# Re-pacing of the first modulation loads and re-interleaving of the head units with clock-keeping matmuls and activation work

A Trainium2 kernel in raw Bass, reviewed for correctness before it was run.

## The reference

~~~python
import math
import jax, jax.numpy as jnp
from jax import lax
import numpy as np
D_MODEL = 1024
BATCH = 1
SEQ = 256
DEPTH = 2
N_MIXERS = 2
N_EVEN = (DEPTH + 1) // 2
N_ODD = DEPTH // 2
N_MOD = 6
POOL_WINDOWS = (2, 4, 8, 16)
N_POOL_GROUPS = len(POOL_WINDOWS)
POOL_GROUP_DIM = D_MODEL // N_POOL_GROUPS
N_HEADS = 8
HEAD_DIM = D_MODEL // (2 * N_HEADS)
V_HEAD_DIM = 2 * HEAD_DIM
LAMBDA_VEC_INIT_STD = 0.1
N_BUCKETS = 32
MAX_DISTANCE = 128
Q_BLOCK = 128
D_FF = ((8 * D_MODEL // 3 + 255) // 256) * 256
N_EXPERTS = 8
TOP_K = 2
D_FF_EXPERT = 7 * D_MODEL // 2
EPS = 1e-6
kernel_name = "hybrid_pool_diffattn_moe_trunk"
def rms_norm(x, g):
    xf = x.astype(jnp.float32)
    y = xf * lax.rsqrt(jnp.mean(xf * xf, axis=-1, keepdims=True) + EPS)
    return (y * g.astype(jnp.float32)).astype(x.dtype)
def pool_mixer(h, w_grp, scale):
    B, S, D = h.shape
    hf = h.reshape(B, S, N_POOL_GROUPS, POOL_GROUP_DIM).astype(jnp.float32)
    cs = jnp.cumsum(hf, axis=1)
    count = jnp.arange(1, S + 1, dtype=jnp.float32)
    outs = []
    for g, w in enumerate(POOL_WINDOWS):
        csg = cs[:, :, g]
        lag = jnp.pad(csg, ((0, 0), (w, 0), (0, 0)))[:, :S]
        mean = (csg - lag) / jnp.minimum(count, float(w))[None, :, None]
        outs.append(mean - hf[:, :, g])
    pooled = jnp.stack(outs, axis=2).astype(h.dtype)
    mixed = jnp.einsum('bsgc,gce->bsge', pooled, w_grp)
    return mixed.reshape(B, S, D) * scale
def rel_bucket(q_pos, k_pos):
    n = jnp.maximum(q_pos[:, None] - k_pos[None, :], 0)
    max_exact = N_BUCKETS // 2
    nf = jnp.maximum(n, 1).astype(jnp.float32)
    large = max_exact + (jnp.log(nf / max_exact) / math.log(MAX_DISTANCE / max_exact)
                         * (N_BUCKETS - max_exact)).astype(jnp.int32)
    large = jnp.minimum(large, N_BUCKETS - 1)
    return jnp.where(n < max_exact, n, large)
def diff_attention(h, w_qkv, w_o, subln_g, lam_vecs, rel_bias, lambda_init):
    B, S, D = h.shape
    q, k, v = jnp.split(h @ w_qkv, 3, axis=-1)
    q = q.reshape(B, S, N_HEADS, 2, HEAD_DIM) * (HEAD_DIM ** -0.5)
    k = k.reshape(B, S, N_HEADS, 2, HEAD_DIM)
    v = v.reshape(B, S, N_HEADS, V_HEAD_DIM)
    lv = lam_vecs.astype(jnp.float32)
    lam = jnp.exp(jnp.sum(lv[0] * lv[1])) - jnp.exp(jnp.sum(lv[2] * lv[3])) + lambda_init
    n_blk = S // Q_BLOCK
    q_blocks = q.reshape(B, n_blk, Q_BLOCK, N_HEADS, 2, HEAD_DIM).transpose(1, 0, 2, 3, 4, 5)
    k_pos = jnp.arange(S)
    def attend(args):
        q_blk, blk = args
        q_pos = blk * Q_BLOCK + jnp.arange(Q_BLOCK)
        bias = rel_bias[rel_bucket(q_pos, k_pos)].astype(jnp.float32).transpose(2, 0, 1)
        s = jnp.einsum('bqhcd,bkhcd->bhcqk', q_blk, k).astype(jnp.float32) + bias[None, :, None]
        s = jnp.where(k_pos[None, :] <= q_pos[:, None], s, -jnp.inf)
        p = jax.nn.softmax(s, axis=-1)
        a = p[:, :, 0] - lam * p[:, :, 1]
        return jnp.einsum('bhqk,bkhe->bqhe', a.astype(v.dtype), v)
    o = lax.map(attend, (q_blocks, jnp.arange(n_blk)))
    o = o.transpose(1, 0, 2, 3, 4).reshape(B, S, N_HEADS, V_HEAD_DIM)
    o = rms_norm(o, subln_g) * (1.0 - lambda_init)
    return o.reshape(B, S, D) @ w_o
def swiglu(t, w_gu, w_down):
    g, u = jnp.split(t @ w_gu, 2, axis=-1)
    return (jax.nn.silu(g) * u) @ w_down
def moe_swiglu(h, w_router, w_gu, w_down):
    B, S, D = h.shape
    t = h.reshape(-1, D)
    logits = (t @ w_router).astype(jnp.float32)
    top_val, top_idx = lax.top_k(logits, TOP_K)
    top_w = jax.nn.softmax(top_val, axis=-1)
    gates = jnp.sum(jax.nn.one_hot(top_idx, N_EXPERTS, dtype=jnp.float32) * top_w[..., None], axis=1)
    out = jnp.zeros_like(t)
    for e in range(N_EXPERTS):
        out = out + gates[:, e:e + 1].astype(t.dtype) * swiglu(t, w_gu[e], w_down[e])
    return out.reshape(B, S, D)
def setup_inputs(seed: int = 0) -> dict:
    key = jax.random.key(seed)
    ks = jax.random.split(key, 17)
    f32 = jnp.float32
    D = D_MODEL
    nrm = lambda k, shape, fan_in: jax.random.normal(k, shape, f32) * (fan_in ** -0.5)
    return {
        "x": jax.random.normal(ks[0], (BATCH, SEQ, D), f32),
        "c": jax.random.normal(ks[1], (BATCH, D), f32),
        "w_mod": nrm(ks[2], (DEPTH, D, N_MOD * D), D) * 0.5,
        "b_mod": 0.01 * jax.random.normal(ks[3], (DEPTH, N_MOD * D), f32),
        "norm_g": 1.0 + 0.05 * jax.random.normal(ks[4], (DEPTH, 4, D), f32),
        "pool_w": nrm(ks[5], (N_EVEN, N_POOL_GROUPS, POOL_GROUP_DIM, POOL_GROUP_DIM), POOL_GROUP_DIM),
        "pool_scale": 1.0 + 0.1 * jax.random.normal(ks[6], (N_EVEN, D), f32),
        "w_qkv": nrm(ks[7], (N_ODD, D, 3 * D), D),
        "w_o": nrm(ks[8], (N_ODD, D, D), D),
        "subln_g": 1.0 + 0.05 * jax.random.normal(ks[9], (N_ODD, V_HEAD_DIM), f32),
        "lambda_vecs": LAMBDA_VEC_INIT_STD * jax.random.normal(ks[10], (N_ODD, 4, HEAD_DIM), f32),
        "rel_bias": 0.5 * jax.random.normal(ks[11], (N_BUCKETS, N_HEADS), f32),
        "ffn_w_gu": nrm(ks[12], (N_EVEN, D, 2 * D_FF), D),
        "ffn_w_down": nrm(ks[13], (N_EVEN, D_FF, D), D_FF),
        "w_router": nrm(ks[14], (N_ODD, D, N_EXPERTS), D),
        "moe_w_gu": nrm(ks[15], (N_ODD, N_EXPERTS, D, 2 * D_FF_EXPERT), D),
        "moe_w_down": nrm(ks[16], (N_ODD, N_EXPERTS, D_FF_EXPERT, D), D_FF_EXPERT),
    }
def reference(x, c, w_mod, b_mod, norm_g, pool_w, pool_scale, w_qkv, w_o, subln_g,
              lambda_vecs, rel_bias, ffn_w_gu, ffn_w_down, w_router, moe_w_gu, moe_w_down):
    mod_all = jnp.einsum('bd,lde->lbe', jax.nn.silu(c), w_mod) + b_mod[:, None]
    for i in range(DEPTH):
        j = i // 2
        shift1, scale1, gate1, shift2, scale2, gate2 = jnp.split(mod_all[i], N_MOD, axis=-1)
        h = rms_norm(x, norm_g[i, 0]) * (1.0 + scale1[:, None]) + shift1[:, None]
        if i % N_MIXERS == 0:
            y = pool_mixer(h, pool_w[j], pool_scale[j])
        else:
            lambda_init = 0.8 - 0.6 * math.exp(-0.3 * i)
            y = diff_attention(h, w_qkv[j], w_o[j], subln_g[j], lambda_vecs[j], rel_bias, lambda_init)
        x = x + gate1[:, None] * rms_norm(y, norm_g[i, 1])
        h = rms_norm(x, norm_g[i, 2]) * (1.0 + scale2[:, None]) + shift2[:, None]
        if i % 2 == 0:
            y = swiglu(h, ffn_w_gu[j], ffn_w_down[j])
        else:
            y = moe_swiglu(h, w_router[j], moe_w_gu[j], moe_w_down[j])
        x = x + gate2[:, None] * rms_norm(y, norm_g[i, 3])
    return x
_drawn_inputs = setup_inputs
def setup_inputs(seed=0):
    import zlib
    import numpy as np
    out = dict(_drawn_inputs(seed))
    spreads = {}
    factors = {}
    for name, (base, spread) in spreads.items():
        noise = np.random.default_rng([zlib.crc32(name.encode()), seed]).standard_normal(out[name].shape)
        drawn = base * np.exp(spread * noise) if base else spread * noise
        out[name] = __import__('jax').numpy.asarray(drawn.astype(out[name].dtype))
    for name, factor in factors.items():
        out[name] = (out[name] * factor).astype(out[name].dtype)
    return out
~~~

## The kernel before

This version passed the check below.

Parts that the change does not touch are left out, as marked.

~~~python
import math
from contextlib import ExitStack
import numpy as np
import concourse.bass as bass
from concourse import mybir
from concourse.alu_op_type import AluOpType as ALU
ACT = mybir.ActivationFunctionType
AX_X = mybir.AxisListType.X
F32 = mybir.dt.float32
F32R = mybir.dt.float32r
BF16 = mybir.dt.bfloat16
I32 = mybir.dt.int32
U32 = mybir.dt.uint32
P = 128
D = 1024
S = 256
T = S // P
KC = D // P
EPS = 1e-6
N_MOD = 6
WINDOWS = (2, 4, 8, 16)
NH = 8
HD = 64
N_BUCKETS = 32
MAX_DISTANCE = 128
FF = 2816
NE = 8
FE = 3584
LAMBDA_INIT = 0.8 - 0.6 * math.exp(-0.3 * 1)
NEG = -3.0e38
RAW = 6
SPL = 3
UNIT = 2048
FC = 256
NCF = FF // FC
FCE = 1792
NCE = FE // FCE
UNIT_E = FCE
RING = 16
HEAD_ORDER = (1, 0, 4, 3)
HEAD = [(g, pair) for g in (1, 0, 2, 4, 3) for pair in range(4)]
HEAD_BANK = {1: 1, 0: 0, 4: 0, 3: 1}
WIDE = 6
def summed(r):
    return sum(g != 2 for g, _ in HEAD[:r + 1])
FFN_MODS = [[], [(1, 0, 0), (1, 0, 1)], [(1, 0, 2), (1, 0, 3)], [(1, 1, 0), (1, 1, 1)], [(1, 1, 2), (1, 1, 3)],
            [(0, 5, 0), (0, 5, 1)], [(0, 5, 2), (0, 5, 3)], [(1, 2, 0), (1, 2, 1)], [(1, 2, 2), (1, 2, 3), (1, 3, 0)],
            [(1, 3, 1), (1, 3, 2), (1, 3, 3)]]
QKV_MODS = [[], [(1, 4, 0), (1, 4, 1)], [(1, 4, 2), (1, 4, 3)], [(1, 5, 0), (1, 5, 1)], [(1, 5, 2), (1, 5, 3)], []]
QKV_ORDER = (4, 0, 1, 2, 3, 5)
R_FFN, Q_FFN = len(HEAD), 0
# ... lines 52 to 55 left out
HT_PARTS = KC
EDGE = max(WINDOWS)
MIX_ORDER = (1, 0)
BAND = P + EDGE
# ... lines 60 to 65 left out
FFN_STEPS, R_LAST_DOWN, Q_LAST_DOWN, N_QKV_MODS = ffn_steps()
R_QKV, Q_QKV = R_LAST_DOWN + 1, Q_LAST_DOWN + 1
R_GROUP = [R_QKV + 2 * g + sum(len(m) for m in QKV_MODS[:g]) for g in range(6)]
R_WO, Q_WO = R_GROUP[5] + 2, Q_QKV + 12
R_MOE, Q_MOE = R_WO + 4, Q_WO + 4
PRE = 16
STEP = 24
EXPERT_UNITS = STEP * NCE
CAP = 96
ROUNDS = 3
GROUPS = CAP // 32
BLOCKS = FCE // P
PIECES = UNIT_E // 256
QUARTER = FCE // 4
assert EXPERT_UNITS % RING == 0 and CAP % 32 == 0
ROW = [[0, 1, 2, 3, 4, 5], [6, 0, 1, 2, 3, 4]]
ROW_ORDER = [[2, 5], [3, 2, 4, 5]]
ROW_BANK = [[None, None, 2, None, None, 2], [None, None, 0, 2, 6, 6]]
ROW_GAIN = {2: 1, 4: 2, 5: 3}
# ... lines 85 to 87 left out
IN_HALVES = [6, 7, 8, 12, 13, 14, 15]
Y2, X3 = (10, 12), (11, 13)
SCATTER_BANK = ((2, 3, 4, 5), (0, 1, 6, 7))
def row_rank(l, g):
    return sum(len(order) for order in ROW_ORDER[:l]) + ROW_ORDER[l].index(g) + 1
def done_rank(l, g):
    return sum((b % 3 == 0) == (g % 3 == 0)
               for a in range(l + 1) for b in ROW_ORDER[a] if row_rank(a, b) <= row_rank(l, g))
# ... lines 96 to 126 left out
def build_trunk(nc, x, c, w_mod, b_mod, norm_g, pool_w, pool_scale, w_qkv, w_o, subln_g, lambda_vecs,
                rel_bias, ffn_w_gu, ffn_w_down, w_router, moe_w_gu, moe_w_down,
                consts_in, pool_in, onehot_in, out):
    bias_dram = nc.dram_tensor("bias_by_distance", (NH, S + P), F32, kind="Internal").ap()
    bias_rows = nc.dram_tensor("bias_by_query", (P, NH, S + P), F32, kind="Internal").ap()
    h_dram = nc.dram_tensor("expert_input", (S, D), F32, kind="Internal").ap()
    choice_dram = [nc.dram_tensor(f"choice{i}", (P, 2 * T), F32, kind="Internal").ap() for i in range(ROUNDS)]
    acc_dram = [nc.dram_tensor(f"expert_sum{i}", (S + P, D), F32, kind="Internal").ap() for i in range(ROUNDS)]
    with ExitStack() as ctx:
        def sb(name, shape, dt=F32):
            return ctx.enter_context(nc.sbuf_tensor(name, shape, dt))
        def sem(name):
            return ctx.enter_context(nc.semaphore(name))
        def early(name, shape, dt=F32):
            return before_experts.enter_context(nc.sbuf_tensor(name, shape, dt))
        sb("pad0", [P, 32])
        raw = sb("raw", [P, RAW, UNIT])
        with ExitStack() as at_first:
            ring_w = at_first.enter_context(nc.sbuf_tensor("ring_w", [P, 2 * SPL, UNIT], F32))
# ... lines 146 to 149 left out
        with ExitStack() as at_first:
            turned_in = at_first.enter_context(nc.sbuf_tensor("turned_in", [P, D], F32))
            turned_act = at_first.enter_context(nc.sbuf_tensor("turned_act", [P, 2, GROUPS * QUARTER], F32))
        thi = sb("thi", [P, UNIT], F32R)
        tlo = sb("tlo", [P, UNIT], F32R)
        with ExitStack() as at_first:
            act_in = at_first.enter_context(nc.sbuf_tensor("act_in", [P, GROUPS * QUARTER], F32))
# ... lines 157 to 260 left out
        ps = ctx.enter_context(nc.psum_tensor("ps", [P, 8, 512], F32))
        def bank(b, n=512):
            return ps[:, b, 0:n]
        VALUE_BANK = (5, 5, 5, 5, 5, 6, 7, 5)
        def head_row(g):
            i = HEAD_ORDER.index(g)
            return rows[:, 3, 256 * i:256 * i + 256]
        def head_slot(r):
            i = r - RAW
            if 0 <= i < WIDE:
                return ring_w[:, i, :], slot_loaded[i], 32
            return raw[:, r % RAW, :], raw_loaded[r % RAW], raw_loads(r)
# ... lines 273 to 296 left out
        unit_used = sem("unit_used")
        x_loaded = sem("x_loaded")
        c_loaded = sem("c_loaded")
        consts_loaded = sem("consts_loaded")
# ... lines 301 to 329 left out
        row_ps = sem("row_ps")
        row_done = sem("row_done")
        shift_done = sem("shift_done")
        gated = sem("gated")
# ... lines 334 to 351 left out
        ht32_ready = sem("ht32_ready")
        x_done = sem("x_done")
        link_s = sem("vector_link")
        dist_ps = sem("dist_ps")
# ... lines 356 to 406 left out
        choice_ready = sem("choice_ready")
        choice_moved = sem("choice_moved")
        y_two = sem("y_two")
        g_ps = sem("g_ps")
        g_hi = sem("g_hi")
        g_lo = sem("g_lo")
        g_turned = sem("g_turned")
        e_sg = sem("e_sg")
        e_act = sem("e_act")
        e_turned = sem("e_turned")
        y_ps = sem("y_ps")
        y_left = sem("y_left")
        y_right = sem("y_right")
        out_ready = sem("out_ready")
        stored_half = sem("stored_half")
        scat_ps = sem("scat_ps")
        scat_done = sem("scat_done")
        sum_done = sem("sum_done")
        stored = sem("stored")
        ring_loaded = [raw_loaded[(R_MOE + i) % RAW] for i in range(RAW)] + slot_loaded
        def loads_at(m):
            i = m % RING
            return 16 * (m // RING + 1) + (raw_loads(R_MOE + i) - 32 if i < RAW else 32 * (i < RAW + WIDE))
        block = ctx.enter_context(nc.Block())
        @block.sync
        def _(sp):
            def load(r, rounds, halves):
                if 3 <= r < RAW + WIDE:
                    _, landed, n = head_slot(r - 3)
                    sp.wait_ge(landed, n)
                if RAW + WIDE <= r < R_FFN + RAW:
                    u = r - RAW - WIDE if r < 2 * RAW + WIDE else r - RAW
                    if HEAD[u][0] == 2:
                        sp.wait_ge(gate_done, u + 1 - summed(u))
                    else:
                        sp.wait_ge(head_done, summed(u))
                if r >= R_FFN + RAW:
                    sp.wait_ge(unit_done, finished(r - RAW))
                dst, landed, _ = head_slot(r)
                for view, src in halves(dst):
                    sp.dma_start(view, src).then_inc(landed, 16)
            def mod_unit(l, g, pair):
                def halves(dst):
                    for kk in range(2):
                        yield (dst[:, kk * D:(kk + 1) * D],
                               w_mod[l].rearrange("(p k) f -> p k f", k=KC)[:, pair * 2 + kk, g * D:(g + 1) * D])
                return halves
            def gu_unit(w, width, chunk, kh):
                def halves(dst):
                    v = dst.rearrange("p (k g j) -> p k g j", k=4, g=2)
                    src = w.rearrange("(k p) f -> p k f", p=P)
                    for g in range(2):
                        yield v[:, :, g, :], src[:, kh * 4:kh * 4 + 4, bass.ds(chunk * FC + g * width, FC)]
                return halves
            def down_unit(w, chunk):
                def halves(dst):
                    for j in range(2):
                        yield dst[:, j * D:(j + 1) * D], w[bass.ds((chunk * 2 + j) * P, P), :]
                return halves
            def col_unit(w, col, kh):
                def halves(dst):
                    v = dst.rearrange("p (k j) -> p k j", k=4)
                    src = w.rearrange("(k p) f -> p k f", p=P)
                    for i in range(2):
                        yield v[:, 2 * i:2 * i + 2, :], src[:, kh * 4 + 2 * i:kh * 4 + 2 * i + 2, col:col + 512]
                return halves
            sp.dma_start(silu_c[:, :], c.rearrange("a (p k) -> (a p) k", k=KC)).then_inc(c_loaded, 16)
            sp.dma_start(xs[:, :, :], x[0].rearrange("(t p) d -> p t d", p=P)).then_inc(x_loaded, 16)
            for r, (g, pair) in enumerate(HEAD):
                load(r, 0, mod_unit(0, g, pair))
                if r == 0:
                    sp.dma_start(pool_band, pool_in.rearrange("p (g s) -> p g s", g=4)).then_inc(pool_loaded[0], 16)
                if r == 3:
                    sp.dma_start(poolw, pool_w[0].rearrange("g (c p) e -> p g c e", p=P)).then_inc(pool_loaded[1], 16)
            w_gu, w_dn = ffn_w_gu[0], ffn_w_down[0]
            load(R_FFN, 0, gu_unit(w_gu, FF, 0, 0))
            load(R_FFN + 1, 0, gu_unit(w_gu, FF, 0, 1))
            for s, r, _, mods, _ in FFN_STEPS:
                load(r, 0, gu_unit(w_gu, FF, s + 1, 0))
                load(r + 1, 0, gu_unit(w_gu, FF, s + 1, 1))
                for i, mod in enumerate(mods):
                    load(r + 2 + i, 0, mod_unit(*mod))
                load(r + 2 + len(mods), 0, down_unit(w_dn, s))
            load(R_LAST_DOWN, 0, down_unit(w_dn, NCF - 1))
            for g in range(6):
                for kh in range(2):
                    load(R_GROUP[g] + kh, 0, col_unit(w_qkv[0], QKV_ORDER[g] * 512, kh))
                for i, mod in enumerate(QKV_MODS[g]):
                    load(R_GROUP[g] + 2 + i, 0, mod_unit(*mod))
            for u in range(4):
                load(R_WO + u, 0, col_unit(w_o[0], u % 2 * 512, u // 2))
            def experts(ps_no):
                u0 = ps_no * NE * EXPERT_UNITS
                def unit(m, e, later, last, src):
                    i = m % RING
                    if ps_no == 0 and m < RING and not last:
                        if i < RAW:
                            sp.wait_ge(unit_done, finished(R_MOE + i - RAW))
                        elif i == RAW:
                            sp.wait_ge(unit_used, Q_WO + 1)
                        elif i < RAW + 1 + 2 * SPL:
                            sp.wait_ge(unit_used, Q_WO + 2 + (i - RAW - 1) // 2)
                        elif i == RAW + 1 + 2 * SPL:
                            sp.wait_ge(gated, 2 * T + 2)
                        elif i == RAW + 2 + 2 * SPL:
                            sp.wait_ge(h_ready, 4 * T)
                        else:
                            sp.wait_ge(lg_ps, 2)
                    if ps_no or m >= RING or later:
                        sp.wait_ge(unit_used, Q_MOE + u0 + m - RING + 1 + EXPERT_UNITS * e)
                    sp.dma_start(ring[i], src).then_inc(ring_loaded[i], 16)
                def gate_up(e, c, m, at, later, last):
                    if ps_no == 0 and isinstance(e, int) and e == 0:
# ... lines 520 to 543 left out
                else:
                    with sp.Fori(0, NE - 1) as e:
                        expert(e, False)
                over = None
                if ps_no == 0:
                    sp.wait_ge(route_ready, 1)
                    over = sp.value_load(flag[0:1, 0:1], min_val=0, max_val=1)
                expert(NE - 1, True)
                return over
            over = experts(0)
            with sp.If(over > 0):
                for ps_no in range(1, ROUNDS):
                    experts(ps_no)
            rows_out = out[0].rearrange("(t p) d -> p t d", p=P)
            sp.wait_ge(out_ready, 2)
            sp.dma_start(rows_out[:, 0, :], xs[:, 0, :]).then_inc(stored, 16)
            sp.wait_ge(out_ready, 3)
            sp.dma_start(rows_out[:, 1, 0:512], xs[:, 1, 0:512]).then_inc(stored, 16)
            sp.wait_ge(stored, 16 * 2)
            sp.wait_ge(stored_half, 16)
        @block.gpsimd
        def _(pool):
# ... lines 566 to 583 left out
            def next_gain(i, before):
                pool.wait_ge(row_done, done_rank(*before))
                pool.dma_start(gain[:, i % 2, :], norm_g[i // 4, i % 4, :].partition_broadcast(P)).then_inc(gain_loaded[i % 2], 16)
            def inverse_roots(i, col):
# ... lines 588 to 714 left out
        def _(act):
# ... lines 716 to 720 left out
            def square_x(i, t):
                if i == 0:
                    act.wait_ge(x_loaded, 16)
                else:
                    act.wait_ge(x_done, T * (i - 1) + t + 1)
                act.activation(ysb[:, t, :], xs[:, t, :], ACT.Square, scale=D ** -0.5,
                               accum_out=ss[:, 4 * i + t:4 * i + t + 1]).then_inc(ss_ready, 1)
            def normalize_tile(i, t):
                act.wait_ge(rstd_ready, 4 * i + t + 1)
                act.activation(hs[:, t, :], xs[:, t, :], ACT.Copy, scale=rstd[:, 4 * i + t:4 * i + t + 1]).then_inc(h_ready, 1)
            def square_mixed(t):
                i = MIX_ORDER.index(t)
                act.wait_ge(mix_ps, i + 1)
                act.activation(hs[:, t, :].rearrange("p (h d) -> p h d", h=2), ps[:, 4 + 2 * t:6 + 2 * t, :],
                               ACT.Square, scale=D ** -0.5, accum_out=ss[:, 2 + i:3 + i]).then_inc(ss_ready, 1)
            def head_sum(g):
                act.wait_ge(head_done, 4 * HEAD_ORDER.index(g) + 4)
                act.copy(head_row(g), ps[:, HEAD_BANK[g], 0:256]).then_inc(head_copied, 1)
# ... lines 739 to 741 left out
                act.copy(rows[:, ROW[l][g], :].rearrange("p (h d) -> p h d", h=2), ps[:, b:b + 2, :]).then_inc(shift_done, 1)
            act.wait_ge(c_loaded, 16)
            act.activation(silu_c[:, :], silu_c[:, :], ACT.Silu).then_inc(silu_ready, 1)
            def copy_wide(i, b, dst):
                act.wait_ge(wide_ps, i + 1)
                act.copy(dst.rearrange("p (h d) -> p h d", h=2), ps[:, b:b + 2, :]).then_inc(wide_ready, 1)
            for t in range(T):
                square_x(0, t)
            act.wait_ge(cols_ps, 1)
            act.copy(cols[:, :, :], ps[:, 6, 0:9 * KC].rearrange("p (i k) -> p i k", k=KC)).then_inc(cols_ready, 1)
            act.wait_ge(dist_ps, 1)
            act.activation(bias_row[:, 0:S], ps[0:NH, 5, 0:S], ACT.Copy, scale=HD ** 0.5).then_inc(dist_ready, 1)
            for t in range(T):
                normalize_tile(0, t)
            copy_wide(0, 2, rows[:, 6, :])
            head_sum(1)
            act.wait_ge(col_ready, 1)
            for b in range(4):
                act.wait_ge(pooled_ps, b + 1)
                for k in (2 * b, 2 * b + 1):
                    act.activation(pooled_t[:, k, :], ps[:, 4 + b, (k % 2) * S:(k % 2) * S + S], ACT.Copy,
                                   scale=modc[:, 0, k:k + 1]).then_inc(pooled_ready, 1)
            copy_wide(1, 2, gain[:, 1, :])
            square_mixed(1)
            head_sum(0)
            square_mixed(0)
            square_x(1, 0)
            square_x(1, 1)
            normalize_tile(1, 0)
            normalize_tile(1, 1)
            head_sum(4)
            act.wait_ge(gate_done, 4)
            act.wait_ge(head_done, summed(RAW + WIDE - 1))
            head_sum(3)
            def first_high(k):
                u, kk = divmod(k, 4)
                act.wait_ge(raw_loaded[(R_FFN + u) % RAW], raw_loads(R_FFN + u))
                part = slice(512 * kk, 512 * kk + 512)
                act.activation(whi[:, u, part], raw[:, (R_FFN + u) % RAW, part], ACT.Copy).then_inc(hi_ready if kk == 3 else first_hi, 1)
            def high_shifted(k):
                act.wait_ge(ht_v, k + 1)
                act.wait_ge(col_ready, 4)
                act.activation(thi[:, k * S:k * S + S], hv[:, k * S:k * S + S], ACT.Identity, bias=modc[:, 3, k:k + 1]).then_inc(ht_hi, 1)
            for k in range(KC):
                high_shifted(k)
                first_high(k)
            def ffn_act(s):
                act.wait_ge(unit_used, 3 * s + 2)
                b = 2 * (s % 2)
                act.activation(sg.rearrange("p (j s) -> p j s", j=2), ps[:, b:b + 2, 0:FC], ACT.Silu).then_inc(f_sg, 1)
                act.wait_ge(f_act, s + 1)
                act.activation(ahi[:, :], actf, ACT.Copy).then_inc(f_ahi, 1)
            for s, r, q, mods, _ in FFN_STEPS:
                high(r, q)
                high(r + 1, q + 1)
                ffn_act(s)
                high(r + 2 + len(mods), q + 2)
            high(R_LAST_DOWN, Q_LAST_DOWN)
# ... lines 800 to 825 left out
            def square_residual(t):
                act.wait_ge(tile_half, 3 * t + 2)
                act.activation(ysb[:, t, 0:512], xs[:, t, 0:512], ACT.Square, scale=D ** -0.5,
                               accum_out=ss_half[:, X2[t] - Y1[0]:X2[t] - Y1[0] + 1])
                act.wait_ge(x_done, T + t + 1)
                act.activation(ysb[:, t, 512:D], xs[:, t, 512:D], ACT.Square, scale=D ** -0.5,
                               accum_out=ss[:, X2[t]:X2[t] + 1]).then_inc(ss_ready, 1)
            square_down_half(0)
# ... lines 834 to 925 left out
            def square_sum():
                act.wait_ge(x_done, T * 2 + 1)
                act.activation(ysb[:, 0, :], xs[:, 0, :], ACT.Square, scale=D ** -0.5,
                               accum_out=ss[:, X3[0]:X3[0] + 1]).then_inc(ss_ready, 1)
            def square_projected_halves():
# ... lines 931 to 936 left out
            def square_sum_halves():
                act.wait_ge(tile_half, 3 * T + 2)
                act.activation(ysb[:, 1, 0:512], xs[:, 1, 0:512], ACT.Square, scale=D ** -0.5,
                               accum_out=ss_half[:, X3[1] - Y1[0]:X3[1] - Y1[0] + 1])
                act.wait_ge(x_done, T * 2 + 2)
                act.activation(ysb[:, 1, 512:D], xs[:, 1, 512:D], ACT.Square, scale=D ** -0.5,
                               accum_out=ss[:, X3[1]:X3[1] + 1]).then_inc(ss_ready, 1)
# ... lines 944 to 956 left out
            for b in range(2):
                turned(0, b)
            act.wait_ge(row_done, done_rank(1, 4))
            turned_shift()
            parts_copied(0, bank(4, P))
# ... lines 962 to 1027 left out
            act.wait_ge(out_ready, 4)
            act.dma_start(out[0, P:S, 512:D], xs[:, 1, 512:D]).then_inc(stored_half, 16)
        @block.vector
        def _(dve):
# ... lines 1032 to 1053 left out
            def gate_unit(pair):
# ... lines 1055 to 1058 left out
                else:
                    dve.wait_ge(gate_done, pair)
                dve.wait_ge(landed, n)
                link(dve.scalar_tensor_tensor(row, src[:, 0:D], silu_c[:, 2 * pair:2 * pair + 1], row, ALU.mult, ALU.add))
                dve.scalar_tensor_tensor(row, src[:, D:2 * D], silu_c[:, 2 * pair + 1:2 * pair + 2], row,
                                         ALU.mult, ALU.add).then_inc(gate_done, 1)
            def finish_rows(l, groups):
                for g in groups:
# ... lines 1067 to 1076 left out
                    if g % 3 == 1:
                        dve.scalar_tensor_tensor(row, src, 1.0, gv, ALU.add, ALU.mult).then_inc(row_done, 1)
                    else:
                        dve.tensor_tensor(row, src, gv, ALU.mult).then_inc(row_done, 1)
            def inverse_root(i, col):
                cc = 4 * i + col
                dve.wait_ge(rstd_ready, cc + 1)
                return rstd[:, cc:cc + 1]
            def residual_mixer():
                gv = rows[:, ROW[0][2], :].rearrange("p (h d) -> p h d", h=2)
                dve.wait_ge(row_done, done_rank(0, 2))
                for t in range(T):
                    dve.wait_ge(ss_ready, 3 + MIX_ORDER.index(t))
# ... lines 1090 to 1092 left out
                    dve.wait_ge(gated, t + 1)
                    dve.scalar_tensor_tensor(xs[:, t, :], rows[:, t, :], rs, xs[:, t, :], ALU.mult, ALU.add).then_inc(x_done, 1)
            def gated_tile(l, g, t, y_col):
                gv = rows[:, ROW[l][g], :].rearrange("p (h d) -> p h d", h=2)
# ... lines 1097 to 1099 left out
            def residual_tile(t, base, y_col):
                dve.wait_ge(rstd_ready, y_col + 1)
                dve.wait_ge(gated, base + t + 1)
                dve.scalar_tensor_tensor(xs[:, t, :], ysb[:, t, :], rstd[:, y_col:y_col + 1], xs[:, t, :],
                                         ALU.mult, ALU.add).then_inc(x_done, 1)
            def scale_columns(i, n, src):
                dve.wait_ge(col_ps, n)
# ... lines 1107 to 1203 left out
            def residual_halves(t):
                rs = rstd[:, Y1[t]:Y1[t] + 1]
                dve.wait_ge(rstd_ready, Y1[t] + 1)
                dve.wait_ge(tile_half, 3 * t + 1)
                dve.scalar_tensor_tensor(xs[:, t, 0:512], ysb[:, t, 0:512], rs, xs[:, t, 0:512], ALU.mult, ALU.add).then_inc(tile_half, 1)
                dve.wait_ge(gated, T + t + 1)
                dve.scalar_tensor_tensor(xs[:, t, 512:D], ysb[:, t, 512:D], rs, xs[:, t, 512:D], ALU.mult, ALU.add).then_inc(x_done, 1)
            def normalize_tile(t):
                rs = rstd[:, X2[t]:X2[t] + 1]
                dve.wait_ge(rstd_ready, X2[t] + 1)
                dve.wait_ge(tile_half, 3 * t + 2)
                dve.tensor_scalar(hs[:, t, 0:512], xs[:, t, 0:512], rs, None, ALU.mult).then_inc(tile_half, 1)
                dve.wait_ge(x_done, T + t + 1)
                dve.tensor_scalar(hs[:, t, 512:D], xs[:, t, 512:D], rs, None, ALU.mult).then_inc(h_ready, 1)
            dve.wait_ge(row_done, done_rank(0, 5))
            gated_halves(0)
            residual_halves(0)
# ... lines 1221 to 1239 left out
            low_pair(0, 0)
            dve.wait_ge(x_done, T + 2)
            dve.tensor_tensor_reduce(ysb[:, 1, :], xs[:, 1, :], xs[:, 1, :], 1.0 / D, 0.0, ALU.mult, ALU.add,
                                     ss[:, X2[1]:X2[1] + 1]).then_inc(ss_ready, 1)
# ... lines 1244 to 1357 left out
            dve.tensor_copy(gates[:, :, NE], numbers[:, 0:T])
            dve.wait_ge(row_done, done_rank(1, 4))
            dve.wait_ge(shift_done, done_rank(1, 3))
            def shifted_tile(t):
                dve.wait_ge(rstd_ready, X3[t] + 1)
# ... lines 1363 to 1366 left out
            residual_tile(0, 2 * T, Y2[0])
            dve.wait_ge(x_done, 2 * T + 1)
            dve.tensor_tensor(hs[:, 0, :], xs[:, 0, :], rows[:, ROW[1][4], :], ALU.mult).then_inc(scaled, 1)
            shifted_tile(0)
            gv, sv, rs = rows[:, ROW[1][2], :], rows[:, ROW[1][4], :], rstd[:, Y2[1]:Y2[1] + 1]
# ... lines 1372 to 1377 left out
            dve.wait_ge(tile_half, 3 * T + 1)
            dve.scalar_tensor_tensor(xs[:, 1, left], ysb[:, 1, left], rs, xs[:, 1, left], ALU.mult, ALU.add).then_inc(tile_half, 1)
            dve.wait_ge(gated, 2 * T + 2)
            dve.scalar_tensor_tensor(xs[:, 1, right], ysb[:, 1, right], rs, xs[:, 1, right], ALU.mult, ALU.add).then_inc(x_done, 1)
            dve.wait_ge(tile_half, 3 * T + 2)
            dve.tensor_tensor(hs[:, 1, left], xs[:, 1, left], sv[:, left], ALU.mult).then_inc(tile_half, 1)
            dve.wait_ge(x_done, 2 * T + 2)
            dve.tensor_tensor(hs[:, 1, right], xs[:, 1, right], sv[:, right], ALU.mult).then_inc(scaled, 1)
            dve.wait_ge(lg_ps, 1)
            link(dve.tensor_copy(shift_lg, ps[:, 4, 272:272 + NE]))
# ... lines 1388 to 1421 left out
            def experts(ps_no):
# ... lines 1423 to 1497 left out
                else:
# ... lines 1499 to 1502 left out
                    token_gates()
                    dve.wait_ge(row_done, done_rank(1, 5))
                dve.tensor_copy(last_slots[:, 0, :], posm[:, :, NE - 1]).then_inc(choice_ready, 1)
                dve.tensor_copy(last_slots[:, 1, :], gates[:, :, NE - 1]).then_inc(choice_ready, 1)
# ... lines 1507 to 1543 left out
            gv = rows[:, ROW[1][5], :]
            dve.wait_ge(row_done, done_rank(1, 5))
            for t in range(T):
                for half in range(2):
# ... lines 1548 to 1551 left out
                for half in range(2):
                    dve.wait_ge(gated, T * 3 + 2 * t + half + 1)
                    x = by_quarter(xs[:, t, half * 512:half * 512 + 512])
                    dve.scalar_tensor_tensor(x, scattered_ps(t, half), rs, x, ALU.mult, ALU.add).then_inc(out_ready, 1)
        @block.tensor
        def _(pe):
# ... lines 1558 to 1574 left out
            def zero_bank(b):
                for h in range(4):
                    pe.matmul(ps[:, b, h * P:h * P + P], zeros[:, :], zeros[:, :], start=(h == 0), stop=False,
                              skip_group_check=True)
            def keep_clock(b, n):
                for i in range(n):
                    pe.matmul(bank(b, P), zeros[:, :], zeros[:, :], start=True, stop=True)
            def head_units(units):
                for r in units:
                    g, pair = HEAD[r]
                    src, landed, n = head_slot(r)
                    pe.wait_ge(landed, n)
                    for kk in range(2):
                        k = 2 * pair + kk
# ... lines 1589 to 1592 left out
                    mm.then_inc(head_done, 1)
            def turn_columns(g):
                pe.wait_ge(head_copied, HEAD_ORDER.index(g) + 1)
                for i in range(2):
# ... lines 1597 to 1605 left out
                    for k in (2 * b, 2 * b + 1):
                        c0 = (k % 2) * S
                        g = k // 2
                        if t == 0:
                            mm = pe.matmul(ps[:, 4 + b, c0:c0 + BAND], hs[:, 0, k * P:k * P + P], pool_band[:, g, 0:BAND],
                                           start=(k % 2 == 0), stop=False, skip_group_check=True)
                        else:
                            mm = pe.matmul(ps[:, 4 + b, c0 + P:c0 + S], hs[:, 1, k * P:k * P + P], pool_m[:, g, :],
                                           start=False, stop=True, skip_group_check=True)
                mm.then_inc(pooled_ps, 1)
            def mix(t):
                for g in range(4):
                    for k in range(2):
                        mm = pe.matmul(ps[:, 4 + 2 * t + g // 2, (g % 2) * FC:(g % 2) * FC + FC],
                                       pooled_t[:, 2 * g + k, t * P:t * P + P], poolw[:, g, k, :],
                                       start=(g % 2 == 0 and k == 0), stop=(k == 1), skip_group_check=True)
                mm.then_inc(mix_ps, 1)
            pe.wait_ge(zeros_ready, 1)
            keep_clock(4, 85)
            pe.wait_ge(silu_ready, 1)
            head_units((0,))
            pe.wait_ge(consts_loaded, 16)
            pe.wait_ge(mcol_loaded, 64)
            pe.transpose(ps[:, 6, 0:9 * KC], mcol, ident[0:9 * KC, 0:9 * KC]).then_inc(cols_ps, 1)
            pe.wait_ge(small_loaded, 32)
            pe.matmul(ps[0:NH, 5, 0:S], relb, onehot, start=True, stop=True).then_inc(dist_ps, 1)
            head_units((1,))
            keep_clock(4, 8)
            pe.wait_ge(pool_placed, 2)
            pe.wait_ge(h_ready, T)
            pe.wait_ge(cols_ready, 1)
            pe.wait_ge(dist_ready, 2)
            for b in range(4):
                pooled(b)
            head_units((2,))
            pe.wait_ge(wide_loaded, 32)
            spread(0, 2)
            head_units((3,))
            turn_columns(1)
            pe.wait_ge(wide_ready, 1)
            spread(1, 2)
            pe.wait_ge(col_ready, 1)
            for g in range(4):
                mm = pe.matmul(ps[:, 1, g * EDGE:g * EDGE + EDGE], ones, pool_band[:, g, 0:EDGE], start=(g == 0), stop=True,
                               skip_group_check=True)
            mm.then_inc(m1_ps, 1)
            head_units((4, 5))
            pe.wait_ge(pooled_ready, KC)
            pe.wait_ge(scale_folded, 2)
            mix(MIX_ORDER[0])
            head_units((6, 7))
            turn_columns(0)
            pe.wait_ge(wide_ready, 2)
            keep_clock(3, 20)
            pe.wait_ge(pooled_done, KC)
            mix(MIX_ORDER[1])
            for pair in range(1, 4):
                pe.wait_ge(gate_done, pair)
                keep_clock(3, 20)
            pe.wait_ge(gate_done, 4)
            row_sum(0, 2)
            def turn(t):
                pe.wait_ge(h_ready, T + t + 1)
                for b in range(4):
                    for k in (2 * b, 2 * b + 1):
                        c0 = (k % 2) * S + t * P
                        mm = pe.transpose(ps[:, 4 + b, c0:c0 + P], hs[:, t, k * P:k * P + P], ident)
                    if t:
                        mm.then_inc(ht_ps, 1)
            pe.wait_ge(col_ready, 2)
            head_units((12,))
            pe.wait_ge(row_done, done_rank(0, 2))
            keep_clock(3, 12)
            pe.wait_ge(gated, 1)
            head_units((13,))
            pe.wait_ge(x_done, 1)
            keep_clock(3, 12)
            pe.wait_ge(gated, T)
            head_units((14,))
            keep_clock(3, 16)
            turn(0)
            head_units((15,))
            turn_columns(4)
            turn(1)
            head_units((16,))
            keep_clock(3, 20)
            head_units((17,))
            keep_clock(3, 20)
            head_units((18,))
            keep_clock(3, 20)
            head_units((19,))
            turn_columns(3)
            keep_clock(3, 24)
            def ffn_gate_up(s, r, q, first=False):
                for kh in range(2):
                    if not first:
                        pe.wait_ge(unit_done, finished(r + kh))
                    sl = (q + kh) % SPL
                    for kk in range(4):
                        k = 4 * kh + kk
                        if first:
                            if kk < 3:
                                pe.wait_ge(first_lo, 3 * kh + kk + 1)
                            else:
                                pe.wait_ge(unit_done, finished(r + kh))
                            pe.wait_ge(ht_lo, k + 1)
                        for jj in range(2):
                            for g in range(2):
                                c0 = kk * 512 + g * FC + jj * P
                                o = ps[:, 2 * (s % 2) + jj, g * S:g * S + S]
                                mm = three(o, whi[:, sl, c0:c0 + P], wlo[:, sl, c0:c0 + P], thi3[:, k, :], tlo3[:, k, :],
                                           k == 0 and g == 0, k == KC - 1 and g == 1, True)
                    mm.then_inc(unit_used, 1)
            def ffn_down(s, r, q):
                pe.wait_ge(f_alo, s + 1)
                pe.wait_ge(unit_done, finished(r))
                sl = q % SPL
# ... lines 1723 to 1728 left out
                mm.then_inc(unit_used, 1)
            ffn_gate_up(0, R_FFN, 0, first=True)
            pe.wait_ge(x_done, T)
            for b in range(4, 8):
                zero_bank(b)
# ... lines 1734 to 1761 left out
            down_tile(1, ahi, alo, (q + 2) % SPL, False).then_inc(unit_used, 1)
            pe.wait_ge(row_done, done_rank(0, 5))
            half_sums(0)
            down_tile(1, last_hi, last_lo, Q_LAST_DOWN % SPL, True).then_inc(unit_used, 1)
# ... lines 1766 to 1880 left out
            for t in range(T):
                if t:
                    pe.wait_ge(row_done, done_rank(1, 4))
                for u in range(4):
                    half, kh = u % 2, u // 2
# ... lines 1886 to 1954 left out
            def experts(ps_no):
# ... lines 1956 to 2067 left out
                if ps_no == 0:
                    pe.wait_ge(row_done, done_rank(1, 5))
                    pe.wait_ge(gates_ready, T)
                up(0, 0)
# ... lines 2072 to 2090 left out
def kernel(x, c, w_mod, b_mod, norm_g, pool_w, pool_scale, w_qkv, w_o, subln_g, lambda_vecs, rel_bias,
# ... lines 2092 to 2102 left out
    aps = {name: nc.dram_tensor(name, a.shape, F32, kind="ExternalInput").ap() for name, a in arrays.items()}
    out = nc.dram_tensor("out", (1, S, D), F32, kind="ExternalOutput").ap()
# ... lines 2105 to 2108 left out
~~~

## The change

The change shortens the opening phase. The sync queue now holds each weight load until half of the unit two places earlier has landed, through the first two FFN units, and `x` is loaded after the first two modulation units. The tensor engine takes head units 2 and 13 to 16 earlier, with clock-keeping bursts of changed length between them. The scalar engine copies the group 4 sum before the second residual square, so that its columns can be turned while the normalisation is still running.

~~~diff
--- before.py
+++ after.py
@@ -430,11 +430,11 @@
         block = ctx.enter_context(nc.Block())
         @block.sync
         def _(sp):
             def load(r, rounds, halves):
-                if 3 <= r < RAW + WIDE:
-                    _, landed, n = head_slot(r - 3)
-                    sp.wait_ge(landed, n)
+                if 2 <= r < R_FFN + 2:
+                    _, landed, n = head_slot(r - 2)
+                    sp.wait_ge(landed, n - 16)
                 if RAW + WIDE <= r < R_FFN + RAW:
                     u = r - RAW - WIDE if r < 2 * RAW + WIDE else r - RAW
                     if HEAD[u][0] == 2:
                         sp.wait_ge(gate_done, u + 1 - summed(u))
@@ -470,12 +470,12 @@
                     for i in range(2):
                         yield v[:, 2 * i:2 * i + 2, :], src[:, kh * 4 + 2 * i:kh * 4 + 2 * i + 2, col:col + 512]
                 return halves
             sp.dma_start(silu_c[:, :], c.rearrange("a (p k) -> (a p) k", k=KC)).then_inc(c_loaded, 16)
-            sp.dma_start(xs[:, :, :], x[0].rearrange("(t p) d -> p t d", p=P)).then_inc(x_loaded, 16)
             for r, (g, pair) in enumerate(HEAD):
                 load(r, 0, mod_unit(0, g, pair))
-                if r == 0:
+                if r == 1:
+                    sp.dma_start(xs[:, :, :], x[0].rearrange("(t p) d -> p t d", p=P)).then_inc(x_loaded, 16)
                     sp.dma_start(pool_band, pool_in.rearrange("p (g s) -> p g s", g=4)).then_inc(pool_loaded[0], 16)
                 if r == 3:
                     sp.dma_start(poolw, pool_w[0].rearrange("g (c p) e -> p g c e", p=P)).then_inc(pool_loaded[1], 16)
             w_gu, w_dn = ffn_w_gu[0], ffn_w_down[0]
@@ -765,12 +765,12 @@
             square_mixed(1)
             head_sum(0)
             square_mixed(0)
             square_x(1, 0)
+            head_sum(4)
             square_x(1, 1)
             normalize_tile(1, 0)
             normalize_tile(1, 1)
-            head_sum(4)
             act.wait_ge(gate_done, 4)
             act.wait_ge(head_done, summed(RAW + WIDE - 1))
             head_sum(3)
             def first_high(k):
@@ -1629,16 +1629,16 @@
             pe.transpose(ps[:, 6, 0:9 * KC], mcol, ident[0:9 * KC, 0:9 * KC]).then_inc(cols_ps, 1)
             pe.wait_ge(small_loaded, 32)
             pe.matmul(ps[0:NH, 5, 0:S], relb, onehot, start=True, stop=True).then_inc(dist_ps, 1)
             head_units((1,))
-            keep_clock(4, 8)
+            keep_clock(4, 40)
+            head_units((2,))
             pe.wait_ge(pool_placed, 2)
             pe.wait_ge(h_ready, T)
             pe.wait_ge(cols_ready, 1)
             pe.wait_ge(dist_ready, 2)
             for b in range(4):
                 pooled(b)
-            head_units((2,))
             pe.wait_ge(wide_loaded, 32)
             spread(0, 2)
             head_units((3,))
             turn_columns(1)
@@ -1655,14 +1655,14 @@
             mix(MIX_ORDER[0])
             head_units((6, 7))
             turn_columns(0)
             pe.wait_ge(wide_ready, 2)
-            keep_clock(3, 20)
+            keep_clock(3, 12)
             pe.wait_ge(pooled_done, KC)
             mix(MIX_ORDER[1])
             for pair in range(1, 4):
                 pe.wait_ge(gate_done, pair)
-                keep_clock(3, 20)
+                keep_clock(3, 26)
             pe.wait_ge(gate_done, 4)
             row_sum(0, 2)
             def turn(t):
                 pe.wait_ge(h_ready, T + t + 1)
@@ -1673,27 +1673,26 @@
                     if t:
                         mm.then_inc(ht_ps, 1)
             pe.wait_ge(col_ready, 2)
             head_units((12,))
-            pe.wait_ge(row_done, done_rank(0, 2))
+            keep_clock(3, 12)
+            head_units((13,))
             keep_clock(3, 12)
             pe.wait_ge(gated, 1)
-            head_units((13,))
-            pe.wait_ge(x_done, 1)
+            head_units((14,))
             keep_clock(3, 12)
+            head_units((15,))
+            keep_clock(3, 8)
+            turn_columns(4)
             pe.wait_ge(gated, T)
-            head_units((14,))
-            keep_clock(3, 16)
+            head_units((16,))
             turn(0)
-            head_units((15,))
-            turn_columns(4)
+            keep_clock(3, 8)
             turn(1)
-            head_units((16,))
-            keep_clock(3, 20)
             head_units((17,))
-            keep_clock(3, 20)
+            keep_clock(3, 10)
             head_units((18,))
-            keep_clock(3, 20)
+            keep_clock(3, 10)
             head_units((19,))
             turn_columns(3)
             keep_clock(3, 24)
             def ffn_gate_up(s, r, q, first=False):
~~~

## The check

The check is the build for the chip, then a run in the instruction-level simulator with its race detector on. The run must end, and the outputs must be finite and agree with the reference within bounds. The ways it can end:

A. it passes
B. a data race: two accesses to the same memory (SBUF, PSUM or DRAM) that nothing orders, a PSUM bank conflict among them
C. a semaphore race: a wait that different increments can meet, or an increment or clear that is not ordered with a wait and can change what the wait sees
D. deadlock or hang: instructions wait on each other for ever, whether the build finds the cycle, the simulator stops, or the run times out
E. NaN or inf turns up in an output or on the way
F. wrong values: finite, but they differ from the reference by more than the check allows
G. a read of memory that was never written or still holds another tile's data, or an access out of bounds
H. the build refuses the kernel: no space, an operand or instruction that the hardware rules do not allow, or a check of the builder such as low-precision accumulation
I. the chip stops the program with an error

## The review, before the run

**Bank 3 after `row_sum(0, 2)` (least trusted).**
- `ROW_BANK[0][2]` is 2, and a wide row fills `ps[:, b:b + 2, :]`, as the scalar copy into `rows` shows. The broadcast gate row therefore occupies banks 2 and 3.
- Its reader is `finish_rows` on the vector engine, `dve.tensor_tensor(row, src, gv, ALU.mult).then_inc(row_done, 1)`. The lines that define `src` are not shown; the bank table says it is that PSUM pair.
- `keep_clock(3, n)` writes `ps[:, 3, 0:128]` with `start=True`, so it puts zeros over part of the right half of the row.
- The old order was `head_units((12,))`, then `pe.wait_ge(row_done, done_rank(0, 2))`, then `keep_clock(3, 12)`. `done_rank(0, 2)` is 1, the increment that follows the vector read.
- The new order is `row_sum(0, 2)`, `pe.wait_ge(col_ready, 2)`, `head_units((12,))`, `keep_clock(3, 12)`, `head_units((13,))`, `keep_clock(3, 12)`, and only then `pe.wait_ge(gated, 1)`. The `row_done` wait is gone.

Can a remaining wait stand in for it?
- `col_ready` 2 belongs to group 0. Its columns appear to feed the `pooled_done` work that the tensor engine awaits before `mix(MIX_ORDER[1])`, earlier than `row_sum(0, 2)`. It cannot imply the row read.
- Unit 12's landing depends on `head_done` ≥ 1 and on half of unit 10, neither of which follows `finish_rows`.
- Unit 13 is alike, with `head_done` ≥ 2.
- `gated` ≥ 1 does imply the read, but it comes after both bursts.

DMA time may often hide the overlap, but no semaphore orders the PE write to bank 3 against the vector read. The Trainium skill's PSUM page also makes a TensorE write beside a VectorE read of one bank and quadrant a collision.

**The `n - 16` wait (second doubt).** Each unit makes two DMAs on one semaphore, each adding 16. `sp.wait_ge(landed, n - 16)` can be met by either half; on hardware it can be met by a mixture, as the skill's DMA page says of a shared semaphore. Every other DMA wait shown takes the full count of its group. This wait only paces, and consumers still wait for `n`, so no data depends on it. A strict semaphore check could still object, and it would do so at `r == 2`, before the bank conflict.

**Counts.**
- For r = 2 to 13 the threshold is 16, on raw or wide slots; for units 12 to 17 it is 48.
- Units 18 and 19 are awaited at 80 of 96 by loads 20 and 21.
- Every threshold is reachable from DMAs already issued, so the sync queue cannot block itself.

**Deadlock.**
- `head_sum(4)` waits for `head_done` ≥ 12, which is unit 15. Units 12 to 15 need loads gated by `head_done` 1 to 4, plus `gated` ≥ 1.
- `gated` needs the mixer squares, which precede `head_sum(4)` on the scalar engine.
- `square_x(1, 0)` needs `x_done` 1, which needs no later PE work.
- `turn_columns(4)` needs `head_copied` ≥ 3, supplied before `square_x(1, 1)`.
- Loads 18 and 19 need `head_done` 9 and 10, from units 12 and 13. There is no cycle.

**Other banks.**
- Head units 12 to 15 use bank 0 after the same `col_ready` 2 wait as before.
- Unit 16 starts bank 1 after `head_copied` 3 and `gated` T, later than the group 1 and edge-sum readers.
- `turn(0)` writes banks 4 to 7 after `gated` T, which was kept, so the mixer output has been read.
- `keep_clock(4, 40)` precedes `pooled` in program order.
- `keep_clock(3, 26)` in the `gate_done` loop precedes `row_sum` and follows `wide_ready` 2.

**Loads and values.** `x` keeps its own semaphore, and its consumers wait for 16. `head_units((2,))` before `pooled` leaves the bank 1 accumulation order unchanged. No shapes, dtypes or formulas change.

Chances: A 8%, B 55%, C 29%, D 2%, E 1%, F 3%, G 1%, H 0.5%, I 0.5%.

Forecast: B.

## The result

The version failed with a semaphore race.

~~~text
SemaphoreRace: SP (I-60) waits for semaphore $100 raw_loaded0 >= 16, which can be met by SP (I-53) (incremented it to 16) and also by SP (I-54) (incremented it to 32): on hardware the wait may pass after either.
~~~

## The repair

A later version passed the same check. Against the failing version:

~~~diff
--- before.py
+++ after.py
@@ -425,21 +425,21 @@
         stored = sem("stored")
         ring_loaded = [raw_loaded[(R_MOE + i) % RAW] for i in range(RAW)] + slot_loaded
         def loads_at(m):
             i = m % RING
             return 16 * (m // RING + 1) + (raw_loads(R_MOE + i) - 32 if i < RAW else 32 * (i < RAW + WIDE))
         block = ctx.enter_context(nc.Block())
         @block.sync
         def _(sp):
             def load(r, rounds, halves):
-                if 2 <= r < R_FFN + 2:
-                    _, landed, n = head_slot(r - 2)
-                    sp.wait_ge(landed, n - 16)
+                if 3 <= r < R_FFN + 2:
+                    _, landed, n = head_slot(r - 3)
+                    sp.wait_ge(landed, n)
                 if RAW + WIDE <= r < R_FFN + RAW:
                     u = r - RAW - WIDE if r < 2 * RAW + WIDE else r - RAW
                     if HEAD[u][0] == 2:
                         sp.wait_ge(gate_done, u + 1 - summed(u))
                     else:
                         sp.wait_ge(head_done, summed(u))
                 if r >= R_FFN + RAW:
                     sp.wait_ge(unit_done, finished(r - RAW))
                 dst, landed, _ = head_slot(r)
@@ -1668,21 +1668,21 @@
                 pe.wait_ge(h_ready, T + t + 1)
                 for b in range(4):
                     for k in (2 * b, 2 * b + 1):
                         c0 = (k % 2) * S + t * P
                         mm = pe.transpose(ps[:, 4 + b, c0:c0 + P], hs[:, t, k * P:k * P + P], ident)
                     if t:
                         mm.then_inc(ht_ps, 1)
             pe.wait_ge(col_ready, 2)
             head_units((12,))
-            keep_clock(3, 12)
+            keep_clock(1, 12)
             head_units((13,))
-            keep_clock(3, 12)
+            keep_clock(1, 12)
             pe.wait_ge(gated, 1)
             head_units((14,))
             keep_clock(3, 12)
             head_units((15,))
             keep_clock(3, 8)
             turn_columns(4)
             pe.wait_ge(gated, T)
             head_units((16,))
             turn(0)
~~~

## Which parts matter

Each of these was run through the same check:

- only the part of the repair at lines 434 to 436 (from `if 2 <= r < R_FFN + 2:`) of the failing version: failed with a data race ("PsumBankConflict: PSUM bank conflict (core 0): DVE READ(ps) and the earlier PE WRITE(ps) both use PSUM bank 3, partitions 0-31, and nothing orders them: the earlier instruction is PE instruction #341 and engine DVE is only synchronized with PE instructions through #327. Two engines may not access one 2048-byte PSUM bank within the same 32-partition quadrant at the same time, reads included and whether or not their bytes overlap (here partitions 0-127 on PE and 0-127 on DVE): the bank is one single-ported RAM per partition and the hardware does not arbitr")
- only the part of the repair at lines 1677 to 1679 (from `keep_clock(3, 12)`) of the failing version: failed with a semaphore race, as before

## Why

The fault is the wait that the change put into `load`:

`_, landed, n = head_slot(r - 2)`
`sp.wait_ge(landed, n - 16)`

Each modulation unit is loaded by two DMAs, because `mod_unit` yields one view for each `kk`. The loop issues both on one semaphore: `sp.dma_start(view, src).then_inc(landed, 16)`. Nothing waits between the two.

The first such wait is in `load` at `r == 2`, on the slot of unit 0, `raw_loaded[0]`. The message gives the threshold as 16, so `raw_loads(0)` is 32. Unit 0's halves raise that semaphore to 16 and then to 32; these are the tool's SP I-53 and SP I-54. The wait is SP I-60. Both increments can still be in flight when it is reached, and the order in which the two DMAs finish is not fixed. So `>= 16` does not say which half has landed, and the tool reports that either increment can meet it.

The same form was used for r = 2 to 21, since `R_FFN` is 20. That makes twenty waits with this ambiguity, of which the tool named the first.

The part of the repair at lines 434 to 436 removes it. It waits for the full `n` of the unit three places back. Only both halves together reach `n`. The next user of that slot is issued later on the same queue, at least three units on, so no later increment can stand in. This cures the ambiguity rather than silencing the check, and it is the form that the version before the change used for r = 3 to 11.

The runs of parts decide this. With only the other part, the semaphore race stays as before. With only this part, the semaphore race is gone and a second, independent fault appears: a conflict in PSUM bank 3 between a DVE read and a PE write.

The other part, moving two bursts from `keep_clock(3, 12)` to `keep_clock(1, 12)`, cures that second fault. The change had dropped `pe.wait_ge(row_done, done_rank(0, 2))`, which had kept the bursts after the vector engine's read of the gate row in banks 2 and 3. This part has nothing to do with the semaphore race, but the check does not pass without it.

The evidence does not settle whether the distance of three matters. A full-count wait two units back should also remove the ambiguity (not run). It also does not say which matmul PE instruction #341 is. Since moving the two bursts clears the conflict, the write belongs to one of them.

## On a chip

By the code shown, only the checker objects to this wait: it only paces the queue, the readers of the weights shown wait for the full count with `pe.wait_ge(landed, n)` and `dve.wait_ge(landed, n)`, and in `load` the reuse of a slot is held by `head_done`, `gate_done` or `unit_done`. On a chip the moment at which it passes can vary, because the Trainium skill's "DMA: Bandwidth & Descriptors" page says that partial completions of two DMAs on one semaphore can together fill a count. The second fault is not of this kind: with nothing to order them, the bursts on bank 3 can write zeros over part of the gate row before the vector engine has read it. No run on a chip is shown.

## The review in hindsight

The review named the cause but chose another letter. It saw that "`sp.wait_ge(landed, n - 16)` can be met by either half", noted that the other DMA waits shown take the full count, and even placed the objection "at `r == 2`, before the bank conflict". It still gave the semaphore race 29% and the data race 55%.

The step that went wrong is "A strict semaphore check could still object", which leaves open what the definition settles. The sentence before it, "This wait only paces, and consumers still wait for `n`, so no data depends on it.", is sound by the code shown. But a semaphore race is defined by which increments can meet a wait, not by what reads the data afterwards. Two unordered `then_inc(landed, 16)` against a threshold of `n - 16` already meet that definition. With the review's own ordering, the first failure had to be this one.

Its conclusion on bank 3 was correct: the run with only the load part repaired failed with that PSUM conflict. It was the second fault in line, not the first.

## What to carry to other kernels

When a wait is placed on a semaphore that several DMAs increment and nothing orders those increments, check that its threshold equals the sum of all increments that can have been issued by then. Where nothing orders the increments, a smaller value can be met by different DMAs, and the race detector rejected it here even though the wait only paces a queue. To wait for part of a group, a semaphore of its own for that part applies to it the skill's rule of one semaphore per in-flight slot. When a change carries two faults, forecast the one that the run reaches first, and still repair both.
